# A change to a kernel

A Trainium2 kernel in Tile. Each change is traced through the code before it is run; then its result is given, and at the end why.

## The inputs

From the reference program:

~~~python
D_MODEL = 2048
BATCH = 1
SEQ = 256
DEPTH = 2
HEAD_DIM = 128
SGU_GROUPS = 8
SGU_CHUNK = 128
SGU_WIDTH = SGU_GROUPS * HEAD_DIM
NSA_HEADS = 8
NSA_KV_GROUPS = 2
NSA_REP = NSA_HEADS // NSA_KV_GROUPS
NSA_WIDTH = NSA_HEADS * HEAD_DIM
KV_WIDTH = NSA_KV_GROUPS * HEAD_DIM
CMP_LEN = 32
CMP_STRIDE = 16
SLC_LEN = 64
SLC_TOP_N = 16
WINDOW = 512
Q_BLOCK = 128
N_BRANCH = 3
FORCE_SCORE = 1e9
EVEN_IN_WIDTH = 2 * SGU_WIDTH + NSA_WIDTH + 6 * KV_WIDTH + N_BRANCH * NSA_HEADS
EVEN_MIX_WIDTH = SGU_WIDTH + NSA_WIDTH
CONV_WIDTH = D_MODEL
CONV_K = 3
D_FF = -(-8 * D_MODEL // (3 * 256)) * 256
N_EVEN = (DEPTH + 1) // 2
N_ODD = DEPTH // 2
EPS = 1e-6
NEG = -1e30
kernel_name = 'hybrid_sgu_nsa_shortconv_trunk'
_drawn_inputs = setup_inputs
def setup_inputs(seed: int = 0) -> dict:
    key = jax.random.key(seed)
    ks = jax.random.split(key, 24)
    nrm = lambda k, shape, fan_in: jax.random.normal(k, shape, jnp.float32) * fan_in ** -0.5
    gain = lambda k, shape: 1.0 + 0.1 * jax.random.normal(k, shape, jnp.float32)
    return {
        'x': jax.random.normal(ks[0], (BATCH, SEQ, D_MODEL), jnp.float32),
        'norm_mix': gain(ks[1], (DEPTH, D_MODEL)),
        'norm_ffn': gain(ks[2], (DEPTH, D_MODEL)),
        'norm_f': gain(ks[3], (D_MODEL,)),
        'w_in_ab': nrm(ks[4], (N_EVEN, D_MODEL, EVEN_IN_WIDTH), D_MODEL),
        'w_out_ab': nrm(ks[5], (N_EVEN, EVEN_MIX_WIDTH, D_MODEL), EVEN_MIX_WIDTH),
        'sgu_w': nrm(ks[6], (N_EVEN, SGU_GROUPS, SGU_CHUNK, SGU_CHUNK), SGU_CHUNK),
        'sgu_b': gain(ks[7], (N_EVEN, SGU_GROUPS, SGU_CHUNK)),
        'sgu_g': gain(ks[8], (N_EVEN, SGU_GROUPS, HEAD_DIM)),
        'cmp_pe_k': 0.1 * jax.random.normal(ks[9], (N_EVEN, CMP_LEN, HEAD_DIM), jnp.float32),
        'cmp_w1_k': nrm(ks[10], (N_EVEN, CMP_LEN, HEAD_DIM, HEAD_DIM), CMP_LEN * HEAD_DIM),
        'cmp_w2_k': nrm(ks[11], (N_EVEN, HEAD_DIM, HEAD_DIM), HEAD_DIM),
        'cmp_pe_v': 0.1 * jax.random.normal(ks[12], (N_EVEN, CMP_LEN, HEAD_DIM), jnp.float32),
        'cmp_w1_v': nrm(ks[13], (N_EVEN, CMP_LEN, HEAD_DIM, HEAD_DIM), CMP_LEN * HEAD_DIM),
        'cmp_w2_v': nrm(ks[14], (N_EVEN, HEAD_DIM, HEAD_DIM), HEAD_DIM),
        'w_in_c': nrm(ks[15], (N_ODD, D_MODEL, 3 * CONV_WIDTH), D_MODEL),
        'conv_w': nrm(ks[16], (N_ODD, CONV_K, CONV_WIDTH), CONV_K),
        'w_out_c': nrm(ks[17], (N_ODD, CONV_WIDTH, D_MODEL), CONV_WIDTH),
        'w_gate': nrm(ks[18], (DEPTH, D_MODEL, D_FF), D_MODEL),
        'w_up': nrm(ks[19], (DEPTH, D_MODEL, D_FF), D_MODEL),
        'w_down': nrm(ks[20], (DEPTH, D_FF, D_MODEL), D_FF),
    }
def setup_inputs(seed=0):
    import zlib
    import numpy as np
    out = dict(_drawn_inputs(seed))
    spreads = {}
    factors = {'cmp_pe_k': 8.0}
    for name, (base, spread) in spreads.items():
        noise = np.random.default_rng([zlib.crc32(name.encode()), seed]).standard_normal(out[name].shape)
        drawn = base * np.exp(spread * noise) if base else spread * noise
        out[name] = __import__('jax').numpy.asarray(drawn.astype(out[name].dtype))
    for name, factor in factors.items():
        out[name] = (out[name] * factor).astype(out[name].dtype)
    return out
~~~

## The kernel

This version passes the check below. Parts that the changes do not touch are left out, as marked.

~~~python
from contextlib import ExitStack
import concourse.bass as bass
import concourse.tile as tile
from concourse import mybir
from concourse.masks import make_identity
from concourse._compat import with_exitstack
F32 = mybir.dt.float32
BF16 = mybir.dt.bfloat16
F32R = mybir.dt.float32r
AF = mybir.ActivationFunctionType
ALU = mybir.AluOpType
AX = mybir.AxisListType
P = 128
S = 256
MT = 2
D = 2048
KT = D // P
DFF = 5632
FKT = DFF // P
NW = 512
EPS = 1e-6
HEADS = 8
# ... lines 23 to 92 stand in the diff
            fn()
    def run(self):
        n = len(self.units)
        i = 0
        while i < n:
            self.at_unit = i
            u = self.units[i]
            c = u.get("chunk")
            if c is None:
                u["use"](*self.hl[i])
                self.ahead(i)
# ... lines 104 to 112 stand in the diff
                for m in range(MT):
                    for j in range(i, i + u["tail"]):
                        self.multiply(j, [m])
                    c["done"](m, c["ps"][m])
                i += u["tail"]
# ... lines 118 to 124 stand in the diff
        while self.hooks:
            self.at_unit = min(self.hooks)
            for fn in self.hooks.pop(self.at_unit):
                fn()
@with_exitstack
def trunk(ctx: ExitStack, tc: tile.TileContext, x, norm_mix, norm_ffn, norm_f, w_in_ab, w_out_ab, sgu_w, sgu_b,
          sgu_g, cmp_pe_k, cmp_w1_k, cmp_w2_k, cmp_pe_v, cmp_w1_v, cmp_w2_v, w_in_c, conv_w, w_out_c, w_gate,
          w_up, w_down, out):
    nc = tc.nc
# ... lines 134 to 147 stand in the diff
    row0 = const.tile([16, P], F32, name="row0")
    xt = x[0].rearrange("(m p) d -> p m d", p=P)
    def x_load(eng, c):
        eng.dma_start(out=h[:, :, c * S:(c + 1) * S], in_=xt[:, :, c * S:(c + 1) * S])
    ident = const.tile([P, P], F32, name="ident")
    make_identity(nc, ident)
    mhalf = const.tile([P, 8], F32, name="mhalf")
    nc.gpsimd.memset(mhalf, -0.5)
    def fold(n):
        t = const.tile([2 * n, n], F32, name=f"fold{n}")
# ... lines 158 to 163 left out
    gains = const.tile([P, 120], F32, name="gains")
    peT = const.tile([P, 64], F32, name="peT")
    g_mix = [gains[:, 0:16], gains[:, 16:32]]
    g_ffn = [gains[:, 32:48], gains[:, 48:64]]
    g_conv = [gains[:, 64 + 16 * j:80 + 16 * j] for j in range(3)]
    g_sgub = gains[:, 112:120]
    def rest_loads():
        t = tok.tile([P, MT, NW], F32, name="tk")
# ... lines 172 to 187 left out
    def transposed_bank(src, c):
        t = bank()
        for k in range(2):
            for m in range(MT):
                nc.tensor.transpose(t[:, k * S + m * P:k * S + (m + 1) * P], src[:, m, c + k * P:c + (k + 1) * P], ident)
        return t.rearrange("p (k s) -> p k s", s=S)
    def transposed(src, c0):
        return [transposed_bank(src, c0 + 2 * b * P) for b in range(2)]
    def split_T(banks, dst, kt0, gain):
        dh, dl = dst
        for b, t in enumerate(banks):
            k0 = kt0 + 2 * b
            if gain is None:
                nc.scalar.activation(dh[:, k0:k0 + 2, :], t, AF.Copy)
                nc.vector.tensor_sub(dl[:, k0:k0 + 2, :], t, dh[:, k0:k0 + 2, :].bitcast(F32))
            else:
                gs = [gain[:, k0 + k:k0 + k + 1] for k in range(2)]
                for k, g in enumerate(gs):
                    nc.scalar.activation(dh[:, k0 + k, :], t[:, k, :], AF.Copy, scale=g)
                for k, g in enumerate(gs):
                    nc.vector.scalar_tensor_tensor(dl[:, k0 + k, :], t[:, k, :], g, dh[:, k0 + k, :].bitcast(F32),
                                                   op0=ALU.mult, op1=ALU.subtract)
    def square_sum(src, into):
        j = small.tile([P, NW], BF16, name="junk", bufs=1)
        nc.scalar.activation(j, src, AF.Square, accum_out=into)
    def rsqrt_mean(ss, n, width, name, r=None):
        v = small.tile([P, width], F32, name="v_" + name)
        nc.vector.tensor_scalar(v, ss, 1.0 / n, EPS, op0=ALU.mult, op1=ALU.add)
        if r is None:
            r = const.tile([P, width], F32, name="r_" + name)
        nc.gpsimd.tensor_tensor(r, v, mhalf[:, :width], op=ALU.pow)
        return r
    def row_scale(ssp, name, r=None):
        ss = small.tile([P, MT], F32, name="ss")
# ... lines 222 to 251 stand in the diff
    ssx = const.tile([P, MT, 4], F32, name="ssp_x")
    r0, r0q, r0h = (const.tile([P, MT], F32, name=n) for n in ("r_x", "r0q", "r0h"))
    def x_squares(c, m):
        square_sum(h[:, m, c * NW:(c + 1) * NW], ssx[:, m, c:c + 1])
    def x_scale():
        row_scale(ssx, "x", r0)
        nc.vector.tensor_scalar_mul(r0q, r0, float(P) ** -0.5)
        nc.vector.tensor_scalar_mul(r0h, r0, 0.5)
    def x_tiles(b):
        split_T([transposed_bank(h, b * S)], (a_h, a_l), 2 * b, g_mix[0])
    NC = 15
    dist, cbias, cmask = [], [], []
    def masks():
        for qt in range(MT):
# ... lines 266 to 283 left out
            cbias.append(b)
            cmask.append(k)
# ... lines 286 to 288 left out
    def mix_loads():
        nc.scalar.dma_start(out=w2[:, 0], in_=cmp_w2_k[0])
        nc.scalar.dma_start(out=w2[:, 1], in_=cmp_w2_v[0])
        nc.scalar.dma_start(out=sw, in_=sgu_w[0].rearrange("g t p -> t g p"))
# ... lines 293 to 299 stand in the diff
    def to_tok(ps, scale, width=NW):
        t = tok.tile([P, MT, NW], F32, name="tk")
        for m in range(MT):
            nc.scalar.activation(t[:, m, :width], ps[m][:, :width], AF.Copy, scale=scale[:, m:m + 1])
        return t
    xc, hid = {}, {}
    def done_cmp(ps):
        x_scale()
        t = []
        def later(i):
            w = tok.tile([P, MT * NW], F32, name="tk")[:, :64 * NC].rearrange("p (l g c) -> p l g c", l=32, g=2)
            v = transposed_bank(t[0], i * S).rearrange("p g (c l) -> p l g c", l=16)
            for j in range(2):
                pe = peT[:, i * 32 + 16 * j:i * 32 + 16 * j + 16]
                nc.vector.tensor_add(w[:, 16 * j:16 * j + 16], v[:, :, :, j:j + NC],
                                     pe[:, :, None, None].to_broadcast([P, 16, 2, NC]))
            xc[i] = yp.tile([P, 32, 2, 2 * NC], F32R, name=f"y{i}")
            w = w.rearrange("p l g c -> p l (g c)")
            nc.scalar.activation(xc[i][:, :, 0], w, AF.Copy)
            nc.vector.tensor_sub(xc[i][:, :, 1], w, xc[i][:, :, 0].bitcast(F32))
# ... lines 320 to 322 left out
    def cmp_hidden(i, q):
        w1 = (cmp_w1_k, cmp_w1_v)[i][0, 8 * q:8 * q + 8].rearrange("l d e -> d l e")
        def use(wh, wl):
# ... lines 326 to 339 left out
        nc.tensor.matmul(t, hv, fold60, start=True, stop=True)
# ... lines 341 to 348 left out
        nc.scalar.activation(q, q, AF.Tanh, scale=GELU_A)
# ... lines 350 to 379 left out
    def done_kv(br):
        def done(ps):
            t = tok.tile([P, MT, NW], F32, name="tk")
            kv[br] = mix.tile([P, MT, S], F32, name=f"kv{br}")
            for m in range(MT):
                nc.scalar.activation(t[:, m, :S], ps[m][:, :S], AF.Copy, scale=r0[:, m:m + 1])
                nc.scalar.activation(kv[br][:, m], ps[m][:, S:], AF.Copy, scale=r0[:, m:m + 1])
            def later():
                b = bank()
                for g in range(2):
                    for m in range(MT):
                        nc.tensor.transpose(b[:, g * S + m * P:g * S + (m + 1) * P], t[:, m, g * P:(g + 1) * P], ident)
                nc.vector.tensor_copy(kT[:, :, br, :], b.rearrange("p (g s) -> p g s", s=S))
            st.at(1, later)
        return done
    gate = mix.tile([P, MT, 24], F32, name="gate")
    wg = []
    def gate_load():
        wg.append(xv.tile([P, 4 * S], F32, name="xv")[:, :KT * 24].rearrange("p (k n) -> p k n", n=24))
        nc.gpsimd.dma_start(out=wg[0], in_=win[:, 4608:4632].rearrange("(k p) n -> p k n", p=P))
    def gate_split():
        t = xv.tile([P, 4 * S], F32R, name="xv")[:, :KT * 48].rearrange("p (k a n) -> p k a n", a=2, n=24)
        nc.scalar.activation(t[:, :, 0], wg[0], AF.Copy)
        nc.vector.tensor_sub(t[:, :, 1], wg[0], t[:, :, 0].bitcast(F32))
        wg.append(t)
    def gate_part(q):
# ... lines 406 to 412 stand in the diff
            t = att.tile([P, 2 * S], F32, name="s")[:48, :S]
            nc.vector.tensor_copy(t, wg[2][:48, :S])
            st.at(1, lambda: gate_out(t))
    def gate_out(t):
        b = bank()
        for m in range(MT):
            nc.tensor.matmul(b[:, m * 24:m * 24 + 24], t[:, m * P:(m + 1) * P], fold48, start=True, stop=True)
        for m in range(MT):
            nc.scalar.activation(gate[:, m], b[:, m * 24:m * 24 + 24], AF.Tanh, scale=r0h[:, m:m + 1])
        nc.vector.tensor_scalar(gate, gate, 0.5, 0.5, op0=ALU.mult, op1=ALU.add)
    qT = mix.tile([P, HEADS, S], F32, name="qT")
    def done_q(g):
        def done(ps):
            t = to_tok(ps, r0q)
            def later():
                for b, v in enumerate(transposed(t, 0)):
                    nc.vector.tensor_copy(qT[:, 4 * g + 2 * b:4 * g + 2 * b + 2, :], v)
            st.at(1, later)
# ... lines 431 to 458 left out
    def probs_T(hd, qt):
        g, nb = hd // 4, qt + 1
# ... lines 461 to 477 left out
        nc.vector.tensor_reduce(mx, s, axis=AX.X, op=ALU.max)
# ... lines 479 to 483 left out
    def weigh_compressed(g, qt, s):
        nc.vector.tensor_mul(s, s, cmask[qt][:, 4 * g:4 * g + 4])
        sm = small.tile([P, 4], F32, name="csm")
        nc.vector.tensor_reduce(sm, s, axis=AX.X, op=ALU.add)
# ... lines 488 to 491 left out
        nc.vector.tensor_mul(s, s, sm[:, :, None].to_broadcast([P, 4, NC]))
    def compressed_T(g, qt):
        t = bank()
        nc.tensor.transpose(t[:, :P], csp[(2 * g + qt) % 2].rearrange("p r n -> p (r n)"), ident)
        for r in range(4):
            rs = slice(32 * r, 32 * r + 32)
            nc.vector.tensor_copy(pcT[rs, r], t[rs, :P])
# ... lines 499 to 507 stand in the diff
                                 p[:, b, k].rearrange("p h q -> p (h q)"), start=first, stop=False)
                first = False
        nc.tensor.matmul(o, kv["vc"][:, g], pcT.rearrange("p r q -> p (r q)"), start=False, stop=True)
        ov = o.rearrange("p (h q) -> p h q", q=P)
        hs, qs = slice(8 + 4 * g, 12 + 4 * g), slice(qt * P, (qt + 1) * P)
        nc.scalar.activation(y_h[:, hs, qs], ov, AF.Copy)
        nc.vector.tensor_sub(y_l[:, hs, qs], ov, y_h[:, hs, qs].bitcast(F32))
    def attention(first, step):
        for g in range(2):
            for qt in range(MT):
                u = first + step * (8 * g + 4 * qt)
                st.hooks.setdefault(u + 1, []).append(lambda g=g, qt=qt: compressed(g, qt))
                st.hooks.setdefault(u + 5, []).append(lambda g=g, qt=qt: compressed_T(g, qt))
                for r in range(4):
                    st.hooks.setdefault(u + step * r, []).append(lambda hd=4 * g + r, qt=qt: scores(hd, qt))
# ... lines 523 to 534 left out
    def done_v(c):
        gs = slice(4 * c, 4 * c + 4)
        def done(ps):
            vg[c] = xv.tile([P, 4 * S], F32, name="xv").rearrange("p (m c) -> p m c", m=MT)
            for m in range(MT):
                nc.scalar.activation(vg[c][:, m], ps[m], AF.Gelu_apprx_tanh, scale=r0[:, m:m + 1])
            st.at(1, squares)
        def squares():
            j = tok.tile([P, MT, NW], F32, name="tk")
            nc.scalar.activation(j, vg[c], AF.Square)
            st.at(1, lambda: norm(j))
        def norm(j):
# ... lines 547 to 552 left out
        def scale(k):
            g = 4 * c + k
            for m in range(MT):
                vs = vg[c][:, m, k * P:(k + 1) * P]
                nc.vector.scalar_tensor_tensor(vs, vs, rv[:, m, g:g + 1], sg_b[:, g * P:(g + 1) * P], op0=ALU.mult,
                                               op1=ALU.mult)
        return done
    def done_u(c):
        sp = []
        def spatial():
            for b in range(2):
                t = bank()
                for k in range(2):
                    g = 4 * c + 2 * b + k
                    kk = 2 * b + k
                    nc.tensor.matmul(t[:, k * S:(k + 1) * S], wT[:, g], vg[c][:, :, kk * P:(kk + 1) * P], start=True,
                                     stop=True)
                sp.append(t)
        def done(ps):
            t = tok.tile([P, MT, NW], F32, name="tk")
            for m in range(MT):
                nc.scalar.activation(t[:, m], ps[m], AF.Gelu_apprx_tanh, scale=r0[:, m:m + 1])
            spatial()
            st.at(1, lambda: gated(t))
        def gated(t):
            for b in range(2):
                for k in range(2):
                    g = 4 * c + 2 * b + k
# ... lines 581 to 587 stand in the diff
    st.gemm(win, G4, 3584, src_a, done_kv(0))
    st.gemm(win, G4, 4096, src_a, done_kv(1), between=cmp_units)
    st.gemm(win, G4, 2048, src_a, done_q(0), between=cmp_units)
    st.gemm(win, G4, 2560, src_a, done_q(1), between=cmp_units)
    st.gemm(win, G4, 1024, src_a, done_v(0))
# ... lines 593 to 600 stand in the diff
        on(min(u, 6), x_squares, u // 2, u % 2)
    on(3, rest_loads)
    on(9, mix_loads)
    on(6, masks)
    on(7, rest_T)
    on(10, gate_load)
    on(14, gate_split)
    for q in range(4):
# ... lines 609 to 734 stand in the diff
            nc.vector.scalar_tensor_tensor(v, ssf[:, m, 3:4], 1.0 / D, nf_ss[:, m:m + 1], op0=ALU.mult, op1=ALU.add)
            r = small.tile([P, 1], F32, name="nf_r")
            nc.gpsimd.tensor_tensor(r, v, mhalf[:, :1], op=ALU.pow)
            hm = h[:, m]
            nc.vector.tensor_mul(hm[:, 3 * NW:], hm[:, 3 * NW:], nf[3])
            for q, dma in zip((0, 3, 1, 2), (nc.sync, nc.scalar, nc.sync, nc.scalar)):
                hs = hm[:, q * NW:(q + 1) * NW]
                if q == 0:
                    nc.scalar.activation(hs, hs, AF.Copy, scale=r)
                else:
                    nc.vector.tensor_scalar_mul(hs, hs, r)
# ... lines 746 to 752 stand in the diff
    nc.scalar.activation(one, mhalf[:, :1], AF.Copy)
    g_ps = bank()
    def keep_warm(n):
        for _ in range(n):
# ... lines 757 to 759 left out
    nc.vector.tensor_copy(gains[:, :16], g_ps[:, :16])
# ... lines 761 to 777 left out
def kernel(**inputs):
# ... lines 779 to 784 left out
    arrays, args = {}, []
    for name in _INS:
        a = _np.ascontiguousarray(inputs[name])
        arrays[f"in_{name}_dram"] = a
        args.append(nc.dram_tensor(f"in_{name}_dram", a.shape, _mybir.dt.from_np(a.dtype), kind="ExternalInput").ap())
    for i, (shape, dtype) in enumerate(_OUTS):
        dt = _mybir.dt.from_np(_np.dtype(dtype))
        args.append(nc.dram_tensor(f"out_{i}_dram", shape, dt, kind="ExternalOutput").ap())
# ... lines 793 to 797 left out
~~~

## The check

Each version is built for the chip and then run in the instruction-level simulator with its race detector on. The run must end, and the outputs must be finite and agree with the reference within bounds. A version can fail by a data race, a semaphore race, a deadlock, NaN or inf, wrong values, a read of memory that it has not written, or a refusal by the build. The simulator fills memory that was never written with NaN and refuses most reads of bytes that still belong to an earlier tile. Tile gives a tile its slot at its first write; tiles of one tag take their slots in the order in which the code first writes them, while other ready work may be reordered; a deadlock over slots is found when the kernel is built. The race detector takes semaphore waits and drains, with what follows from them, as order. Queue order serves between TensorE's matmuls and transposes, except in the row-tile case below; on another engine it does not order a compute instruction's write after an earlier compute instruction's read, whatever the distance. It also counts as data races, when nothing orders them, two engines on one PSUM bank and 32-partition quadrant, reads included; two matmuls from different row tiles of one tiling mode into one bank and quadrant; and two Pool instructions in which different Q7 cores both read or both write the same 16 partitions, the cores being counted from each operand's start partition. A wait on an engine's compute instruction covers its earlier compute instructions. Most reads of SBUF or PSUM bytes last written under another tensor's name are refused, padding included.

## Change 1, to the kernel above

~~~diff
--- before.py
+++ after.py
@@ -23,70 +23,166 @@
 GELU_A = 0.7978845608028654
 GELU_B = 0.044715
 NEG = -1e30
+LATE_PAD = 32
 AHEAD = 3
 PROBS, VALUES = 4, 6
+PARTS = (4, 4, 3)
+SUMS = {2: 0, 4: 1, 6: 2}
+BANK = ((1, 3), (2, 7))
+P1, P5, P6, P7 = FREE = (0, 4, 5, 6)
+class Operand:
+    def __init__(self, h=None, l=None, sh=None, sl=None):
+        self.h, self.l, self.sh, self.sl = h, l, sh, sl
+    def tile(self, kt, m):
+        sl = slice(m * P, (m + 1) * P)
+        return self.h[:, kt, sl], self.l[:, kt, sl]
+    def sum(self, kp, i):
+        return self.sh[:, SUMS[kp], i], self.sl[:, SUMS[kp], i]
 class Stream:
-    def __init__(self, nc, raws, parts, psg):
-        self.nc, self.raws, self.parts, self.psg = nc, raws, parts, psg
+    def __init__(self, nc, raws, parts, psum):
+        self.nc, self.raws, self.psum = nc, raws, psum
+        self.ring, self.slot = [(parts, i) for i in range(AHEAD + 1)], 0
+        self.sums = None
         self.raw_plan, self.units = [], []
         self.raw, self.hl = {}, {}
         self.loaded = self.split_to = 0
         self.hooks = {}
         self.at_unit = 0
+        self.turn = 0
+    def bank(self, key):
+        return self.psum[key in FREE].tile([P, NW], F32, name="pm" if key in FREE else "pg")
+    def widen(self, pool):
+        self.ring.insert(self.slot, (pool, len(self.ring)))
+        self.sums = pool
     def gemm(self, w, groups, n0, src, done, tail=0, between=None):
         chunk = {"ps": None, "done": done}
         for gi, g in enumerate(groups):
             k0, gk = g if isinstance(g, tuple) else (g, 4)
             ri = len(self.raw_plan)
-            self.raw_plan.append((w[k0 * P:(k0 + gk) * P, n0:n0 + NW].rearrange("(k p) n -> p k n", p=P), gk * NW))
+            self.raw_plan.append([(w[k0 * P:(k0 + gk) * P, n0:n0 + NW].rearrange("(k p) n -> p k n", p=P), 0, gk * NW)])
             for j in range(gk // 2):
                 self.units.append({
-                    "raw": ri, "j": j, "k0": k0 + 2 * j, "src": src, "chunk": chunk, "free": j == gk // 2 - 1,
+                    "raw": ri, "at": 2 * j, "k0": k0 + 2 * j, "src": src, "chunk": chunk, "free": j == gk // 2 - 1,
                     "first": gi == 0 and j == 0, "last": gi == len(groups) - 1 and j == gk // 2 - 1, "tail": 0,
                 })
             if between and gi < len(groups) - 1:
                 ap, use = between.pop(0)
-                self.units.append({"raw": len(self.raw_plan), "j": 0, "use": use, "free": True})
-                self.raw_plan.append((ap, 2 * NW))
+                self.units.append({"raw": len(self.raw_plan), "at": 0, "use": use, "free": True})
+                self.raw_plan.append([(ap, 0, 2 * NW)])
         if tail:
             self.units[-tail]["tail"] = tail
+    def block(self, ws, order, src, begun, summed, done):
+        first = len(self.units)
+        chunk = {"banks": {}, "uses": {}}
+        last_sum = max(i for i, (_, seven) in enumerate(order) if seven)
+        for qi, (kp, seven) in enumerate(order):
+            k0 = 2 * kp
+            ri = len(self.raw_plan)
+            self.raw_plan.append([(w[(kb + k0) * P:(kb + k0 + 2) * P, n0:n0 + NW].rearrange("(k p) n -> p k n", p=P),
+                                   2 * n * NW, 2 * NW) for n, (w, kb, n0) in enumerate(ws)])
+            def t(k, m, k0=k0):
+                return lambda: src.tile(k0 + k, m)
+            def s(i, kp=kp):
+                return lambda: src.sum(kp, i)
+            if not seven:
+                us = [{"raw": ri, "at": 2 * n, "mms": [(k, t(k, m), BANK[n][m]) for m in range(MT) for k in range(2)]}
+                      for n in range(2)]
+            else:
+                ts = []
+                def sums13(ri=ri, ts=ts):
+                    r = self.raw[ri]
+                    ts.append(self.sums.tile([P, 3, NW], F32, name="ts", bufs=2))
+                    self.nc.vector.tensor_add(ts[0][:, 0:2], r[:, 0:4:3], r[:, 2:3].to_broadcast([P, 2, NW]))
+                def sum2(ri=ri, ts=ts):
+                    r = self.raw[ri]
+                    self.nc.vector.tensor_add(r[:, 2], ts[0][:, 0], r[:, 3])
+                def sum4(ri=ri, ts=ts):
+                    r = self.raw[ri]
+                    self.nc.vector.tensor_add(ts[0][:, 2], r[:, 2], r[:, 1])
+                us = [
+                    {"raw": ri, "at": 0, "mms": [(0, t(0, 0), P1), (1, t(1, 0), BANK[0][0])]},
+                    {"raw": ri, "ts": ts, "at": 0, "prep": sums13, "mms": [(0, s(1), P5), (1, s(0), P7)]},
+                    {"raw": ri, "at": 2, "prep": sum2, "mms": [(0, s(2), P6), (1, s(3), BANK[1][0])]},
+                    {"raw": ri, "ts": ts, "at": 2, "w": 1, "prep": sum4, "mms": [(0, t(1, 1), BANK[0][1])]},
+                ]
+            for j, u in enumerate(us):
+                i = len(self.units)
+                u.update(chunk=chunk, free=j == (2 if seven else 1))
+                for x, (_, _, key) in enumerate(u["mms"]):
+                    chunk["uses"].setdefault(key, []).append((i, x))
+                self.units.append(u)
+            if qi == last_sum:
+                self.on(len(self.units) - 3, lambda: summed(0, chunk["banks"]))
+                self.on(len(self.units) - 1, lambda: summed(1, chunk["banks"]))
+        end = len(self.units)
+        self.on(end - 1, lambda: done(0, chunk["banks"]))
+        self.on(end, lambda: done(1, chunk["banks"]))
+        for u, fn in begun:
+            self.on(first + u, fn)
+    def on(self, unit, fn, *args):
+        self.hooks.setdefault(unit, []).append(lambda: fn(*args))
     def at(self, delay, fn):
         self.hooks.setdefault(self.at_unit + delay, []).append(fn)
     def load(self):
         if self.loaded < len(self.raw_plan):
-            ap, n = self.raw_plan[self.loaded]
             t = self.raws.tile([P, 4 * NW], F32, name="raw")
-            self.nc.sync.dma_start(out=t[:, :n].rearrange("p (k n) -> p k n", n=ap.shape[-1]), in_=ap)
+            for ap, c0, n in self.raw_plan[self.loaded]:
+                self.nc.sync.dma_start(out=t[:, c0:c0 + n].rearrange("p (k n) -> p k n", n=ap.shape[-1]), in_=ap)
             self.raw[self.loaded] = t.rearrange("p (k n) -> p k n", n=NW)
             self.loaded += 1
-    def split(self, pieces=(slice(0, 2),)):
-        u = self.units[self.split_to]
+    def prep(self, i):
+        if i < len(self.units):
+            fn = self.units[i].pop("prep", None)
+            if fn:
+                fn()
+    def split(self, pieces=None):
+        i = self.split_to
+        u = self.units[i]
         nc = self.nc
-        src = self.raw[u["raw"]][:, 2 * u["j"]:2 * u["j"] + 2, :]
-        hv = self.parts.tile([P, 2, NW], F32R, name="wh")
-        lv = self.parts.tile([P, 2, NW], F32R, name="wl")
-        for ks in pieces:
+        self.prep(i)
+        w = u.get("w", 2)
+        src = u["ts"][0] if "ts" in u else self.raw[u["raw"]]
+        src = src[:, u["at"]:u["at"] + w, :]
+        pool, k = self.ring[self.slot]
+        self.slot = (self.slot + 1) % len(self.ring)
+        hv = pool.tile([P, 2, NW], F32R, name=f"wh{k}")
+        lv = pool.tile([P, 2, NW], F32R, name=f"wl{k}")
+        for ks in pieces or (slice(0, w),):
             nc.scalar.activation(hv[:, ks], src[:, ks], AF.Copy)
+            if "mms" in u and not u["free"]:
+                self.prep(i + 1)
             nc.vector.tensor_sub(lv[:, ks], src[:, ks], hv[:, ks].bitcast(F32))
-        self.hl[self.split_to] = (hv, lv)
+        self.hl[i] = (hv, lv)
         self.split_to += 1
         if u["free"]:
+            self.prep(i + 1)
             self.load()
     def multiply(self, i, ms=range(MT)):
         nc = self.nc
         u = self.units[i]
-        ps = u["chunk"]["ps"]
         hv, lv = self.hl[i]
-        xh, xl = u["src"]
+        c = u["chunk"]
+        if "mms" in u:
+            for x, (j, op, key) in enumerate(u["mms"]):
+                uses = c["uses"][key]
+                if uses[0] == (i, x):
+                    c["banks"][key] = self.bank(key)
+                ps = c["banks"][key]
+                xh, xl = op()
+                nc.tensor.matmul(ps, xh, hv[:, j, :], start=uses[0] == (i, x), stop=False)
+                nc.tensor.matmul(ps, xh, lv[:, j, :], start=False, stop=False)
+                nc.tensor.matmul(ps, xl, hv[:, j, :], start=False, stop=uses[-1] == (i, x))
+            return
+        ps = c["ps"]
         for k in range(2):
             kt = u["k0"] + k
             for m in ms:
-                sl = slice(m * P, (m + 1) * P)
-                nc.tensor.matmul(ps[m], xh[:, kt, sl], hv[:, k, :], start=u["first"] and k == 0, stop=False)
-                nc.tensor.matmul(ps[m], xh[:, kt, sl], lv[:, k, :], start=False, stop=False)
-                nc.tensor.matmul(ps[m], xl[:, kt, sl], hv[:, k, :], start=False, stop=u["last"] and k == 1)
+                xh, xl = u["src"].tile(kt, m)
+                nc.tensor.matmul(ps[m], xh, hv[:, k, :], start=u["first"] and k == 0, stop=False)
+                nc.tensor.matmul(ps[m], xh, lv[:, k, :], start=False, stop=False)
+                nc.tensor.matmul(ps[m], xl, hv[:, k, :], start=False, stop=u["last"] and k == 1)
     def ahead(self, i):
-        while self.split_to < min(len(self.units), i + 1 + min(AHEAD, 2 + i // 8)):
+        while self.split_to < min(len(self.units), i + 1 + min(len(self.ring) - 1, 2 + i // 8)):
             self.split()
     def after(self, i):
         for fn in self.hooks.pop(i, []):
@@ -104,9 +200,10 @@
                 self.after(i)
                 i += 1
                 continue
-            if u["first"]:
-                c["ps"] = [self.psg.tile([P, NW], F32, name="pg") for _ in range(MT)]
-            if u["tail"]:
+            if u.get("first"):
+                c["ps"] = [self.bank(k) for k in BANK[self.turn]]
+                self.turn ^= 1
+            if u.get("tail"):
                 for j in range(i, i + u["tail"]):
                     while self.split_to <= j:
                         self.split()
@@ -118,7 +215,7 @@
                 continue
             self.multiply(i)
             self.ahead(i)
-            if u["last"]:
+            if u.get("last"):
                 c["done"](c["ps"])
             self.after(i)
             i += 1
@@ -134,14 +231,15 @@
     ctx.enter_context(tc.manual_schedule())
     const = ctx.enter_context(tc.tile_pool(name="const", bufs=1))
     raws = ctx.enter_context(tc.tile_pool(name="raws", bufs=3))
-    parts = ctx.enter_context(tc.tile_pool(name="parts", bufs=AHEAD + 1))
+    parts = ctx.enter_context(tc.tile_pool(name="parts", bufs=1))
     acts = ctx.enter_context(tc.tile_pool(name="acts", bufs=1))
+    yp = ctx.enter_context(tc.tile_pool(name="yp", bufs=1))
     small = ctx.enter_context(tc.tile_pool(name="small", bufs=2))
     psg = ctx.enter_context(tc.tile_pool(name="psg", bufs=4, space=bass.MemoryType.PSUM))
     psm = ctx.enter_context(tc.tile_pool(name="psm", bufs=4, space=bass.MemoryType.PSUM))
+    st = Stream(nc, raws, parts, (psg, psm))
     def bank():
-        return psm.tile([P, NW], F32, name="pm")
-    st = Stream(nc, raws, parts, psg)
+        return st.bank(P1)
     h = acts.tile([P, MT, D], F32, name="h")
     a_h = acts.tile([P, KT, S], F32R, name="a_h")
     a_l = acts.tile([P, KT, S], F32R, name="a_l")
@@ -222,30 +320,89 @@
         nc.vector.tensor_reduce(ss, ssp, axis=AX.X, op=ALU.add)
         return rsqrt_mean(ss, D, MT, name, r)
     R = {}
-    def norm_from(name, gain, after=None):
+    late = {}
+    def x_split(src, dst, kp, gain=None):
+        ks = slice(2 * kp, 2 * kp + 2)
+        if kp not in SUMS:
+            split_T([src.rearrange("p (k m) c -> p k (m c)", k=2)], (dst.h, dst.l), 2 * kp, gain)
+            return
+        xs = late["pool"].tile([P, 8, P], F32, name="xs")
+        if gain is None:
+            a = src
+            if src.space == bass.MemoryType.PSUM:
+                a = xs[:, :4]
+                nc.scalar.activation(a, src, AF.Copy)
+        else:
+            a = xs[:, :4]
+            for k in range(2):
+                nc.scalar.activation(a[:, 2 * k:2 * k + 2], src[:, 2 * k:2 * k + 2], AF.Copy,
+                                     scale=gain[:, 2 * kp + k:2 * kp + k + 1])
+        v = a.rearrange("p (k m) c -> p k (m c)", k=2)
+        nc.scalar.activation(dst.h[:, ks], v, AF.Copy)
+        nc.vector.tensor_sub(xs[:, 4:6], a[:, 0:2], a[:, 1:4:2])
+        nc.vector.tensor_sub(xs[:, 6], a[:, 0], xs[:, 5])
+        nc.vector.tensor_sub(xs[:, 7], a[:, 2], xs[:, 6])
+        i = SUMS[kp]
+        nc.scalar.activation(dst.sh[:, i], xs[:, 4:], AF.Copy)
+        nc.vector.tensor_sub(dst.l[:, ks], v, dst.h[:, ks].bitcast(F32))
+        nc.vector.tensor_sub(dst.sl[:, i], xs[:, 4:], dst.sh[:, i].bitcast(F32))
+    def x_pair(src, c, dst, kp, gain=None):
+        x_split(transposed_bank(src, c).rearrange("p k (m c) -> p (k m) c", m=MT), dst, kp, gain)
+    def open_late():
+        next_region()
+        pool = late["pool"] = region("late")
+        pool.tile([P, LATE_PAD], F32, name="pad")
+        for n in ("a", "x"):
+            for x in "hl":
+                late[n + x] = pool.tile([P, len(SUMS), 4, P], F32R, name=f"s{n}_{x}")
+        src_a.sh, src_a.sl = late["ah"], late["al"]
+        st.widen(pool)
+    def second_operand():
+        src_x.h, src_x.l = (yp.tile([P, KT, S], F32R, name=f"y{i}") for i in range(2))
+        if late:
+            src_x.sh, src_x.sl = late["xh"], late["xl"]
+    def summed(part, b):
+        if part == 0:
+            g, u = (late["pool"].tile([P, MT, NW], F32, name=n) for n in ("ga", "ub"))
+            late["g"], late["u"] = g, u
+            nc.scalar.activation(g[:, 0], b[P1], AF.Copy)
+            return
+        g, u = late["g"], late["u"]
+        nc.vector.tensor_sub(u[:, 0], b[P6], g[:, 0])
+        nc.vector.tensor_sub(g[:, 1], b[P7], u[:, 0])
+        nc.vector.tensor_sub(u[:, 1], b[P5], g[:, 1])
+        nc.vector.tensor_add(u[:, 0], b[P5], u[:, 0])
+    R = {}
+    def norm_from(name, gain):
         ssp = const.tile([P, MT, 4], F32, name="ssp_" + name)
-        def block(c):
-            def done(ps):
-                for m in range(MT):
-                    hs = h[:, m, c * NW:(c + 1) * NW]
-                    nc.vector.tensor_add(hs, ps[m], hs)
-                    square_sum(hs, ssp[:, m, c:c + 1])
-                def later():
-                    split_T(transposed(h, c * NW), (a_h, a_l), 4 * c, gain)
-                    if c == 3:
-                        R[name] = row_scale(ssp, name)
-                        if after:
-                            after()
-                st.at(1, later)
-            return done
-        return block
+        def squares(c, m):
+            square_sum(h[:, m, c * NW:(c + 1) * NW], ssp[:, m, c:c + 1])
+        def pair(kp):
+            x_pair(h, kp * S, src_a, kp, gain)
+        def scale():
+            R[name] = row_scale(ssp, name)
+        return squares, pair, scale
+    def add_to_h(n2, squares=None):
+        c0 = 2 * n2 * NW
+        def sums(part, b):
+            summed(part, b)
+            if part:
+                for n, t in enumerate((late["g"], late["u"])):
+                    hs = h[:, :, c0 + n * NW:c0 + (n + 1) * NW]
+                    nc.vector.tensor_add(hs, hs, t)
+        def done(n, b):
+            for m in range(MT):
+                hs = h[:, m, c0 + n * NW:c0 + (n + 1) * NW]
+                nc.vector.tensor_add(hs, b[BANK[n][m]], hs)
+                if squares:
+                    squares(2 * n2 + n, m)
+        return sums, done
     stage = ExitStack()
     def region(name, bufs=1):
         return stage.enter_context(tc.tile_pool(name=name, bufs=bufs, reuse_waits="tile"))
     def next_region():
         stage.close()
     mix = region("mix")
-    yp = region("yp")
     tok = region("tok", 2)
     att = region("att", 2)
     xv = region("xv", 2)
@@ -293,7 +450,7 @@
         nc.scalar.dma_start(out=sg_b, in_=sgu_g[0].rearrange("g c -> (g c)").partition_broadcast(P))
         nc.gpsimd.affine_select(out=sw, in_=sw, compare_op=ALU.is_ge, fill=0.0, base=0, pattern=[[0, 8], [-1, P]],
                                 channel_multiplier=1)
-    src_a, src_y = (a_h, a_l), [None, None]
+    src_a, src_x = Operand(a_h, a_l), Operand()
     G4 = [0, 4, 8, 12]
     win = w_in_ab[0]
     kv = {}
@@ -406,7 +563,7 @@
         if q == 0:
             wg.append(bank())
         for kt in range(4 * q, 4 * q + 4):
-            for xs in src_a:
+            for xs in (a_h, a_l):
                 nc.tensor.matmul(wg[2][:48, :S], wg[1][:, kt].rearrange("p a n -> p (a n)"), xs[:, kt],
                                  start=kt == 0 and xs is a_h, stop=kt == KT - 1 and xs is a_l)
         if q == 3:
@@ -499,9 +656,9 @@
     def values(g, qt):
         o = bank()
         p, first = pT.pop((g, qt)), True
-        if src_y[0] is None:
-            src_y[:] = [yp.tile([P, KT, S], F32R, name=f"y{i}") for i in range(2)]
-        y_h, y_l = src_y
+        if src_x.h is None:
+            second_operand()
+        y_h, y_l = src_x.h, src_x.l
         for b in range(2):
             for k in range(qt + 1):
                 nc.tensor.matmul(o, kv[b][:, k, g * P:(g + 1) * P],
@@ -581,7 +738,7 @@
                     us = t[:, :, (2 * b + k) * P:(2 * b + k + 1) * P]
                     nc.vector.scalar_tensor_tensor(us, sp[b][:, k * S:(k + 1) * S].rearrange("p (m c) -> p m c", m=MT),
                                                    g_sgub[:, g:g + 1], us, op0=ALU.add, op1=ALU.mult)
-            st.at(2, lambda: split_T(transposed(t, 0), src_y, 4 * c, None))
+            st.at(2, lambda: split_T(transposed(t, 0), (src_x.h, src_x.l), 4 * c, None))
         return done
     cmp_units = [cmp_hidden(i, q) for i in range(2) for q in range(4)]
     st.gemm(win, [(0, 2), (2, 2), (4, 2), (6, 2), 8, 12], 3072, src_a, done_cmp)
@@ -593,8 +750,7 @@
     st.gemm(win, G4, 1536, src_a, done_v(1))
     st.gemm(win, G4, 0, src_a, done_u(0))
     st.gemm(win, G4, 512, src_a, done_u(1))
-    def on(u, fn, *args):
-        st.hooks.setdefault(u, []).append(lambda: fn(*args))
+    on = st.on
     for u in range(6):
         on(u, x_tiles, u + 2)
     for u in range(8):
@@ -609,126 +765,163 @@
         on(16 + q, gate_part, q)
     on(24, spatial_weights)
     attention(42, 2)
-    blk = norm_from("f0", g_ffn[0])
-    for c in range(4):
-        st.gemm(w_out_ab[0], [0, 8, 12, 4], c * NW, src_y, blk(c))
-    ff = {}
-    def feed_forward(layer, rname, blk):
-        src = [None, None]
-        def done_gate_ff(c):
-            def done(ps):
-                if c == 0:
-                    next_region()
-                    big = region(f"big{layer}")
-                    ff["tk"] = region(f"fft{layer}")
-                    src[0] = big.tile([P, FKT, S], F32R, name="t_h")
-                    src[1] = big.tile([P, FKT, S], F32R, name="t_l")
-                t = ff["tk"].tile([P, MT, NW], F32, name="ga")
-                for m in range(MT):
-                    nc.scalar.activation(t[:, m], ps[m], AF.Silu, scale=R[rname][:, m:m + 1])
-                ff["g"] = t
-            return done
-        def done_up(c):
-            def done(ps):
-                t = ff["g"]
-                for m in range(MT):
-                    nc.vector.scalar_tensor_tensor(t[:, m], ps[m], R[rname][:, m:m + 1], t[:, m], op0=ALU.mult,
-                                                   op1=ALU.mult)
-                def later():
-                    split_T(transposed(t, 0), src, 4 * c, None)
-                st.at(1, later)
-            return done
-        for c in range(11):
-            st.gemm(w_gate[layer], G4, c * NW, src_a, done_gate_ff(c))
-            st.gemm(w_up[layer], G4, c * NW, src_a, done_up(c))
-        for c in range(4):
-            st.gemm(w_down[layer], list(range(0, FKT, 4)), c * NW, src, blk(c), tail=AHEAD + 1 if layer and c == 3 else 0)
-    feed_forward(0, "f0", norm_from("c1", g_mix[1]))
-    cv = {}
-    wc = w_in_c[0]
-    src_z = [None, None]
-    def done_cg(c):
+    N8 = [(0, False), (1, False), (2, True), (3, False), (4, True), (5, False), (6, True), (7, False)]
+    F8 = [(k, k in (4, 6)) for k in range(8)]
+    N6 = [(0, False), (1, False), (2, True), (3, False), (4, True), (5, False)]
+    begun = []
+    f0 = norm_from("f0", g_ffn[0])
+    def out_ab(c, squares, pair, scale):
         def done(ps):
             if c == 0:
-                next_region()
-                pool = region("conv")
-                cv["p"] = region("convt", 2)
-                src_z[0] = pool.tile([P, KT, S], F32R, name="z_h")
-                src_z[1] = pool.tile([P, KT, S], F32R, name="z_l")
-                r2 = const.tile([P, MT], F32, name="r2")
-                nc.vector.tensor_mul(r2, R["c1"], R["c1"])
-                cv["r2"] = r2
-            t = cv["p"].tile([P, MT, NW], F32, name="cg")
+                open_late()
             for m in range(MT):
-                nc.scalar.activation(t[:, m], ps[m], AF.Copy, scale=cv["r2"][:, m:m + 1])
-            cv["t"] = t
-        return done
-    def done_z(c):
-        def done(ps):
-            t = cv["t"]
-            for m in range(MT):
-                nc.vector.tensor_mul(t[:, m], ps[m], t[:, m])
-            def later():
-                zc = cv["p"].tile([P, 4, S], F32, name="zc")
-                for b, v in enumerate(transposed(t, 0)):
-                    for k in range(2):
-                        kt = 4 * c + 2 * b + k
-                        o, z = zc[:, 2 * b + k], v[:, k]
-                        nc.scalar.activation(o, z, AF.Copy, scale=g_conv[2][:, kt:kt + 1])
-                        for j, lag in ((1, 1), (0, 2)):
-                            nc.vector.scalar_tensor_tensor(o[:, lag:], z[:, :S - lag], g_conv[j][:, kt:kt + 1],
-                                                           o[:, lag:], op0=ALU.mult, op1=ALU.add)
-                cv["zc"] = zc
-            st.at(1, later)
-        return done
-    def done_bg(c):
-        def done(ps):
-            t = cv["p"].tile([P, MT, NW], F32, name="bg")
-            for m in range(MT):
-                nc.scalar.activation(t[:, m], ps[m], AF.Copy, scale=R["c1"][:, m:m + 1])
-            def later():
-                zc = cv["zc"]
-                for b, v in enumerate(transposed(t, 0)):
-                    y, ks = zc[:, 2 * b:2 * b + 2], slice(4 * c + 2 * b, 4 * c + 2 * b + 2)
-                    nc.vector.tensor_mul(y, v, y)
-                    nc.scalar.activation(src_z[0][:, ks], y, AF.Copy)
-                    nc.vector.tensor_sub(src_z[1][:, ks], y, src_z[0][:, ks].bitcast(F32))
-            st.at(1, later)
+                hs = h[:, m, c * NW:(c + 1) * NW]
+                nc.vector.tensor_add(hs, ps[m], hs)
+                squares(c, m)
+            st.at(1, lambda: pair(2 * c))
+            st.at(1 if c < 3 else 2, lambda: pair(2 * c + 1))
+            if c == 3:
+                st.at(3, scale)
         return done
     for c in range(4):
-        st.gemm(wc, G4, D + c * NW, src_a, done_cg(c))
-        st.gemm(wc, G4, 2 * D + c * NW, src_a, done_z(c))
-        st.gemm(wc, G4, c * NW, src_a, done_bg(c))
-    blk = norm_from("f1", g_ffn[1])
-    for c in range(4):
-        st.gemm(w_out_c[0], G4, c * NW, src_z, blk(c))
+        st.gemm(w_out_ab[0], [0, 8, 12, 4], c * NW, src_x, out_ab(c, *f0))
+    def feed_forward(layer, rname, norm, order=N8):
+        c0 = 0
+        for part, nb in enumerate(PARTS):
+            for c in range(c0, c0 + nb):
+                def done(n, b, c=c, kb=4 * c0):
+                    g, u = late["g"], late["u"]
+                    for m in range(MT):
+                        t = (g, u)[n][:, m]
+                        nc.vector.tensor_add(t, b[BANK[n][m]], t)
+                        r = R[rname][:, m:m + 1]
+                        if n == 0:
+                            nc.scalar.activation(t, t, AF.Silu, scale=r)
+                    if n:
+                        for m in range(MT):
+                            nc.vector.scalar_tensor_tensor(g[:, m], u[:, m], R[rname][:, m:m + 1], g[:, m], op0=ALU.mult,
+                                                           op1=ALU.mult)
+                def pairs(b, c=c, c0=c0):
+                    if c == c0 and b == 0:
+                        second_operand()
+                    x_pair(late["g"], b * S, src_x, 2 * (c - c0) + b)
+                st.block([(w_gate[layer], 0, c * NW), (w_up[layer], 0, c * NW)], F8 if c == 0 else N8, src_a, begun[:],
+                         summed, done)
+                begun[:] = [(2, lambda p=pairs: p(0)), (3, lambda p=pairs: p(1))]
+            last = part == len(PARTS) - 1
+            for n2 in range(2):
+                if last and layer == 1 and n2 == 1:
+                    break
+                sums, done = add_to_h(n2, norm[0] if last else None)
+                ws = [(w_down[layer], 4 * c0, 2 * n2 * NW), (w_down[layer], 4 * c0, (2 * n2 + 1) * NW)]
+                st.block(ws, N8 if nb == 4 else N6, src_x, begun[:], sums, done)
+                begun[:] = norm[1](n2) if last else []
+            c0 += nb
+    def then_pairs(pair, scale):
+        def begin(n2):
+            k = 4 * n2
+            if n2 == 0:
+                return [(2, lambda: (pair(0), pair(1))), (3, lambda: (pair(2), pair(3)))]
+            return [(2, lambda: pair(4)), (3, lambda: pair(5)), (4, lambda: pair(6)), (5, lambda: pair(7)), (6, scale)]
+        return begin
+    squares, pair, scale = norm_from("c1", g_mix[1])
+    feed_forward(0, "f0", (squares, then_pairs(pair, scale)))
+    cv = {}
+    top = ExitStack()
+    wc = w_in_c[0]
+    def open_conv():
+        cv["p"] = top.enter_context(tc.tile_pool(name="convt", bufs=2, reuse_waits="tile"))
+        r2 = cv["r2"] = const.tile([P, MT], F32, name="r2")
+        nc.vector.tensor_mul(r2, R["c1"], R["c1"])
+    def done_cz(c):
+        def done(n, b):
+            if c == 0 and n == 0:
+                open_conv()
+            g, u = late["g"], late["u"]
+            for m in range(MT):
+                t = (g, u)[n][:, m]
+                nc.vector.tensor_add(t, b[BANK[n][m]], t)
+                if n == 0:
+                    nc.scalar.activation(t, t, AF.Copy, scale=cv["r2"][:, m:m + 1])
+            if n:
+                nc.vector.tensor_mul(g, u, g)
+        def conv(b):
+            if b == 0:
+                cv[c] = cv["p"].tile([P, 4, S], F32, name="zc")
+            v = transposed_bank(late["g"], b * S)
+            for k in range(2):
+                kt = 4 * c + 2 * b + k
+                o, z = cv[c][:, 2 * b + k], v[:, k]
+                nc.scalar.activation(o, z, AF.Copy, scale=g_conv[2][:, kt:kt + 1])
+                for j, lag in ((1, 1), (0, 2)):
+                    nc.vector.scalar_tensor_tensor(o[:, lag:], z[:, :S - lag], g_conv[j][:, kt:kt + 1],
+                                                   o[:, lag:], op0=ALU.mult, op1=ALU.add)
+        return done, [(2, lambda: conv(0)), (3, lambda: conv(1))]
+    def done_bg(c):
+        def done(n, b):
+            t = (late["g"], late["u"])[n]
+            for m in range(MT):
+                nc.vector.tensor_add(t[:, m], b[BANK[n][m]], t[:, m])
+                nc.scalar.activation(t[:, m], t[:, m], AF.Copy, scale=R["c1"][:, m:m + 1])
+        def gated(n, b):
+            if c == 0 and n == 0 and b == 0:
+                second_operand()
+            y = cv[c + n][:, 2 * b:2 * b + 2]
+            nc.vector.tensor_mul(y, transposed_bank((late["g"], late["u"])[n], b * S), y)
+            x_split(y.rearrange("p k (m c) -> p (k m) c", m=MT), src_x, 2 * (c + n) + b)
+        if c == 0:
+            return done, [(2, lambda: gated(0, 0)), (2, lambda: gated(0, 1)), (3, lambda: gated(1, 0)),
+                          (3, lambda: gated(1, 1))]
+        return done, [(2, lambda: gated(0, 0)), (3, lambda: gated(0, 1)), (4, lambda: gated(1, 0)),
+                      (5, lambda: gated(1, 1))]
+    order = F8
+    for c in (0, 2):
+        for cc in (c, c + 1):
+            done, then = done_cz(cc)
+            st.block([(wc, 0, D + cc * NW), (wc, 0, 2 * D + cc * NW)], order, src_a, begun[:], summed, done)
+            begun[:] = then
+            order = N8
+        done, then = done_bg(c)
+        st.block([(wc, 0, c * NW), (wc, 0, (c + 1) * NW)], N8, src_a, begun[:], summed, done)
+        begun[:] = then
+    squares, pair, scale = norm_from("f1", g_ffn[1])
+    begin = then_pairs(pair, scale)
+    for n2 in range(2):
+        sums, done = add_to_h(n2, squares)
+        st.block([(w_out_c[0], 0, 2 * n2 * NW), (w_out_c[0], 0, (2 * n2 + 1) * NW)], N8 if n2 else F8, src_x, begun[:], sums,
+                 done)
+        begun[:] = begin(n2)
     nf = {}
     ssf = const.tile([P, MT, 4], F32, name="ssp_o")
     ov = out[0].rearrange("(m p) d -> p m d", p=P)
+    def load_gain(c):
+        nf[c] = nf["p"].tile([P, NW], F32, name="nfg")
+        nc.gpsimd.dma_start(out=nf[c], in_=norm_f[c * NW:(c + 1) * NW].partition_broadcast(P))
+    def gain(c):
+        hs = h[:, :, c * NW:(c + 1) * NW]
+        nc.vector.tensor_mul(hs, hs, nf[c][:, None, :].to_broadcast([P, MT, NW]))
+    def last_squares(c, m):
+        square_sum(h[:, m, c * NW:(c + 1) * NW], ssf[:, m, c:c + 1])
+    def last_begin(n2):
+        def gains():
+            top.close()
+            nf["p"] = region("norm", 2)
+            load_gain(0)
+            load_gain(1)
+        return [(2, gains), (5, lambda: gain(0)), (6, lambda: gain(1)), (7, lambda: (load_gain(2), load_gain(3)))]
     def last(c):
         def add(m, ps):
             hs = h[:, m, c * NW:(c + 1) * NW]
             nc.vector.tensor_add(hs, ps, hs)
-            square_sum(hs, ssf[:, m, c:c + 1])
-        def load_gain(cc):
-            nf[cc] = nf["p"].tile([P, NW], F32, name="nfg")
-            nc.gpsimd.dma_start(out=nf[cc], in_=norm_f[cc * NW:(cc + 1) * NW].partition_broadcast(P))
-        def gain():
-            hs = h[:, :, c * NW:(c + 1) * NW]
-            nc.vector.tensor_mul(hs, hs, nf[c][:, None, :].to_broadcast([P, MT, NW]))
+            last_squares(c, m)
         def done(ps):
-            if c == 0:
-                nf["p"] = region("norm", 2)
-                load_gain(0)
-            load_gain(c + 1)
             for m in range(MT):
                 add(m, ps[m])
-            st.at(3, gain)
-            if c == 2:
-                def partial():
-                    nc.vector.tensor_reduce(nf_ss, ssf[:, :, 0:3], axis=AX.X, op=ALU.add)
-                    nc.vector.tensor_scalar(nf_ss, nf_ss, 1.0 / D, EPS, op0=ALU.mult, op1=ALU.add)
-                st.at(4, partial)
+            st.at(2, lambda: gain(c))
+            def partial():
+                nc.vector.tensor_reduce(nf_ss, ssf[:, :, 0:3], axis=AX.X, op=ALU.add)
+                nc.vector.tensor_scalar(nf_ss, nf_ss, 1.0 / D, EPS, op0=ALU.mult, op1=ALU.add)
+            st.at(3, partial)
         def done_tail(m, ps):
             add(m, ps)
             v = small.tile([P, 1], F32, name="nf_v")
@@ -746,7 +939,13 @@
                 dma.dma_start(out=ov[:, m, q * NW:(q + 1) * NW], in_=hs)
         return done_tail if c == 3 else done
     nf_ss = const.tile([P, MT], F32, name="nf_ss")
-    feed_forward(1, "f1", last)
+    feed_forward(1, "f1", (last_squares, last_begin))
+    u0 = len(st.units)
+    for c in (2, 3):
+        w = w_down[1][4 * sum(PARTS[:2]) * P:]
+        st.gemm(w, [0, 4, 8], c * NW, src_x, last(c), tail=AHEAD + 1 if c == 3 else 0)
+    for u, fn in begun:
+        on(u0 + u, fn)
     nc.sync.dma_start(out=row0, in_=norm_mix[0].rearrange("(k p) -> k p", p=P))
     x_load(nc.sync, 0)
     one = small.tile([P, 1], F32, name="one")
~~~

### Trace

1. The hunks, in order.
- Constants: `LATE_PAD`, `PARTS = (4, 4, 3)`, `SUMS`, bank keys `BANK`, `FREE`; class `Operand`.
- `Stream`: a ring of tags `wh{k}`/`wl{k}` with bufs=1; `bank(key)` takes `pg` or `pm` (4 slots each); `block` adds a seven-product scheme; `ts` (bufs=2); `prep`.
- `run`: `u.get`, gemm banks from `pg`.
- `yp` becomes a permanent pool.
- `x_split`, `open_late` (closes the mixer regions, opens `late`), `summed`, `add_to_h`.
- `src_x` replaces `src_y` and `src_z`, tags `y0`, `y1`.
- Feed-forward, conv and final norm rebuilt on `block`; `top` holds `convt`.

2. Does the seven-product algebra hold? Let a_km be the x tile (k, m) and w_kn the weight; `r = [w00, w10, w01, w11]`.
x sums: s0 = a00−a01, s1 = a01−a11, s2 = a00−a11+... by code `xs[4:6] = a[0:2] − a[1:4:2]` with a = [a00, a01, a10, a11]: s0 = a00−a01, s1 = a01−a11; s2 = a00−s1; s3 = a10−s2.
Weights: `ts0 = w00+w01`, `ts1 = w11+w01`, `r2 = ts0+w11`, `ts2 = r2+w10`.
P1 = a00·w00; P5 = s1·ts0; P7 = s0·ts1; P6 = s2·r2.
Banks: (n0,m0) a10·w10; (n1,m0) s3·w11; (n0,m1) a11·ts2.
- C(n0,m0) = P1 + a10·w10. Correct.
- U = P6−P1. C(n0,m1) = P7−U + a11·ts2. Coefficient of a00: (w11+w01) − (w00+w01+w11) + w00 = 0. a01: −(w11+w01) + r2 = w00. a11: −r2 + ts2 = w10. Correct.
- `u0 = P5+U` plus s3·w11. a00: r2−w00−w11 = w01. a01: ts0−r2+w11 = 0. a11: −ts0+r2−w11 = 0. a10: w11. Correct.
- `u1 = P5−g1` = s1·ts0 − (a01·w00 − a11·r2) = a01·w01 + a11·w11. Correct, and bank 7 takes only plain pairs.

3. Unit numbering. N8 has 22 units: kp0 0-1, kp1 2-3, kp2 4-7, kp3 8-9, kp4 10-13, kp5 14-15, kp6 16-19, kp7 20-21. `summed(0)` sits at 20−3 = 17, after P1's last use at 16; `summed(1)` at 19, after P5, P7 (17) and P6 (18). F8 has 20 units with sevens at 8-11 and 14-17. N6 has 16 with sevens at 4-7 and 10-13. `done(0)` follows unit end−2, the last n=0 unit; `done(1)` sits after the next block's unit 0.

4. `pg` rotation. A block takes keys 1, 3 at unit 0 and 2, 7 at unit 1. The next block's unit 0 reuses the slots of 1, 3, read in `done(0)`, already issued. Its unit 1 reuses 2, 7, read by `done(1)` at hook 0. Going from block to the final gemms, `done(1)` at u0 reads 2, 7 and the c=3 gemm takes them six units later. Each bank's first matmul has `start=True` and owns a whole bank.

5. `pm` rotation against the begun hooks. P1, P5, P7, P6 are taken at units 4, 5, 5, 6 in N8/N6; P5, P7, P6 are held to `summed(1)`, P1 to `summed(0)`. A `bank()` between P6's take at unit 6 and P1's last use would deadlock. N8/N6 blocks carry hooks only at 2 and 3, with at most four banks, each read at once. Hooks at 4 and 5 (`begin(1)`, `gated` for c=2) fall on `F8 if c == 0`, the first `done_cz` block and `w_out_c` n2=0, all F8, where P1 is first taken at 8. `out_ab(3)` places pairs at units 0 and 1 of an F8 block. No fifth bank is wanted.

6. Are operands written before their matmul? Down block n2=0: `pairs` write kp6, kp7 at hooks 2, 3, read at 16 and 20 (N6: kp4, kp5 read at 10, 14). After `begin(1)`: kp4 at hook 2, read at 8; kp5, 6, 7 at 3, 4, 5, read at 12, 14, 18. `pair(0..3)` overwrite `a_h` during a down block reading only `src_x`. `second_operand()` fires at hook 2 of the second gate block of a part, after every reader of the old `y0`, `y1`; part 2 writes tiles 0-11 and N6 and the final gemms `[0, 4, 8]` read only those. F8 skips kp2's sums; later N8 blocks read them, written by `pair(2)` after `open_late` sets `src_a.sh`. For `w_out_ab` `src_x.sh` is unused.

7. `late["g"]` lifetime. `pairs`, `conv`, `gated` read it at hooks 2-5; the next `summed(0)` reallocates `ga`, `ub` at 11, 15 or 17. `add_to_h.sums` reads all of g and u after `summed(0)` and `summed(1)` have written both halves. `R[rname]` is set at hook 6 (or 2) and read at the block's end; `open_conv` reads `R["c1"]` at unit 19.

8. Raw overwrite and `ts`. `sum2` writes `r[:, 2]` in the split of unit 1 of a seven group, after `sums13` read it on the same tile, so Tile's tracking supplies the wait. Unit 0 reads only r0, r1. `sum4` is issued at `prep(i + 1)` before `self.load()` in the free unit, so it reads r1, r2 before that raw slot is reused. With `"w": 1` only `hv[:, 0]` is written, and the matmul uses j=0.

9. Ring. `widen` inserts key 4 at the current slot, so the next split uses `wh4` in `late`; lookahead becomes 4 with five slots. Split i+4 reuses the slot of i−1, already multiplied. The tail of 4 needs no new split.

10. Does `open_late` close regions still in use? It runs in `done` of `w_out_ab` c=0, after matmuls reading all 16 tiles of `src_x`. The `gated` split hook fires three units after `done_u(1)`, and tiles 4-7 are ordered last (`[0, 8, 12, 4]`, units 6-7). The attention hook offsets at lines 523-534 are left out. `yp` stays open.

11. SBUF per partition, late phase: raws 24 KiB, parts 32, h 16, a_h/a_l 32, yp 32, small about 2.4. `late`: sums 24, `xs` 4, `ga`/`ub` 8, `ts` 12, `wh4`/`wl4` 8, pad 128 B. Total about 194.5 KiB plus `const`, plus `convt` 8 KiB, about 205 with const near 2.5 KiB. The Trainium skill page "SBUF — State Buffer" gives about 208 KiB usable; in bytes 139,264 + 57,472 + 8,192 = 204,928, leaving about 7,900 of about 212,800 for `small` and `const`, whose tiles total about 4.9 KiB. `zc` needs two slots: cv0, cv1 are consumed at hooks 2-3 of block cz(2), cv2 is taken in cz(3).

12. Legality. Each vector op in `summed`, `done` and `gated` has at most one PSUM input. ScalarE and VectorE on one bank are serialised by Tile. `top.close()` precedes opening `norm`. `pad` is never written or read; whether the builder objects is not visible. `gain(0)`, `gain(1)` at hooks 5, 6 follow the squares of `done(1)` at hook 0; `nf[2]`, `nf[3]` load at 7 = 5+2, registered by `on` before `st.at(2, gain)` appends, so `nf[2]` exists first.

13. Weighing. No printed line yields a fault. The riskiest new access is the four-bank `pm` hold, closed by `F8 if c == 0 else N8` and the hook placement in step 5. Residual risk lies in space and region reuse at `open_late`. The forecast is a pass.

Verdict before the run: it passes the check (chance of passing: 77 in 100).

### Result

The version read memory that it had not written, or went out of bounds.

~~~text
RuntimeError: Attempt to read data for sbuf tensor nf_ss_146 (id: 36) accessed memory that's uninitialized
~~~

## Trying a fix

The message names `nf_ss`; 146 and 36 only identify the tensor. Its only printed writer is `partial`, which the change queues with `st.at(3, partial)`. Each final gemm, `[0, 4, 8]`, has six units. Gemm c=2 therefore calls `done` at u0+5, and `partial` lands at u0+8. Gemm c=3 spans u0+6 to u0+11 with a tail of `AHEAD + 1`, four, which starts at u0+8. The tail branch multiplies and calls `done_tail` for both m, and `nf_ss[:, m:m + 1]` is read there. Hooks of u0+8 come only later. Previously, an eight-unit gemm and delay 4 put `partial` one unit before the tail. The repair must emit it by u0+7, after c=2's squares; delay 2 does that and leaves the tail's length alone. `gain(2)` and the gain loads already sit at u0+7.

~~~diff
--- before.py
+++ after.py
@@ -922,5 +922,5 @@
                 nc.vector.tensor_reduce(nf_ss, ssf[:, :, 0:3], axis=AX.X, op=ALU.add)
                 nc.vector.tensor_scalar(nf_ss, nf_ss, 1.0 / D, EPS, op0=ALU.mult, op1=ALU.add)
-            st.at(3, partial)
+            st.at(2, partial)
         def done_tail(m, ps):
             add(m, ps)
~~~

At u0+7 `partial` is emitted after all twelve squares... namely columns 0 to 2 of `ssf` for both m are written by u0+5, and `done_tail` follows at u0+8. It takes no extra tile or bank. It follows `gain(2)`, whose load waits only for earlier gains, so no cycle arises. What remains is a second fault in the output values or a race that this read hid; the failing read lies near the kernel's end, so a pass is likely. Chance of passing: 88 in 100.

The patched version passed the check.

The patch cures the fault: `partial` now precedes the tail. It was run in the simulator, not on a chip. It gives up nothing of the change; calling `partial()` directly in `done` is another place, not run. Two counts were wrong. For "an eight-unit gemm", `list(range(0, FKT, 4))` gave 22 units, so `partial` came fifteen units before the tail. For "all twelve squares", columns 0 to 2 for two `m` make six. Of "the gain loads", only `load_gain(2)` and `load_gain(3)` sit at u0+7; `load_gain(0)` and `load_gain(1)` sit at u0+2.

## Why change 1 failed

The rule comes from the code of `run`: a tail branch consumes its units in one go, does `i += u["tail"]` and continues without `self.after(i)`. A hook placed on a tail unit therefore runs only in the closing `while self.hooks` loop, after `done_tail`. Before the change, the 22 units per chunk left 19 units from `done` to the tail, so a delay of 4 was safe.

The code settles that a chip would be harmed: `r` would come from stale SBUF bytes and scale every output row (not run).

The trace in hindsight. Step 12 reached this function and stopped one hook short. It worked out "`nf[2]`, `nf[3]` load at 7 = 5+2", so it had `done` of c=2 at u0+5, but it never placed `st.at(3, partial)` at 5+3 = 8. No step names `nf_ss` or asks who writes it before `done_tail` reads it.

Step 9 looked at the tail only for splits: "The tail of 4 needs no new split." That holds, but it did not ask whether hooks fire on tail units. The tail starts at 12 − 4 = 8, and comparing the two eights would have shown the read before the write.

Step 13's "No printed line yields a fault" is therefore false. In step 2, the opening fragment "s2 = a00−a11+..." is also wrong as it stands; the same line replaces it by s2 = a00−s1 = a00−a01+a11. The patched version moves only the hook that step 12 left out.

To carry over. When a change shortens a chunk or alters the delay of a deferred hook, compute the absolute unit of every hook and compare it with the unit of its first reader. Include branches of the driver loop, such as a tail, that skip the hooks.
